# A change to a kernel

A Trainium2 kernel in Tile. Each change is traced through the code before it is run; then its result is given, and at the end why.

## The inputs

From the reference program:

~~~python
D_MODEL = 1024
BATCH = 1
SEQ = 1024
DEPTH = 1
MIX_WIDTH = D_MODEL
SGU_GROUPS = 4
SGU_CH = D_MODEL // 8
SGU_WIDTH = SGU_GROUPS * SGU_CH
CHUNK = 128
DIFF_HEADS = 4
DIFF_QK_DIM = D_MODEL // 16
DIFF_V_DIM = 2 * DIFF_QK_DIM
DIFF_QK_WIDTH = DIFF_HEADS * 2 * DIFF_QK_DIM
DIFF_WIDTH = DIFF_HEADS * DIFF_V_DIM
Q_BLOCK = 128
IN_WIDTH = 2 * SGU_WIDTH + 2 * DIFF_QK_WIDTH + DIFF_WIDTH
MEM_LEN = 256
MEM_HEADS = 4
MEM_HEAD_DIM = D_MODEL // MEM_HEADS
MEM_WIDTH = MEM_HEADS * MEM_HEAD_DIM
N_GROUPS = 4
EXPERTS_PER_GROUP = 8
N_EXPERTS = N_GROUPS * EXPERTS_PER_GROUP
TOP_K = 2
D_EXPERT = D_MODEL // 2
EXPERT_BLOCK = 128
RMS_EPS = 1e-6
LN_EPS = 1e-5
kernel_name = "hymba_sgu_diffattn_alibi_memxattn_hmoe"
_drawn_inputs = setup_inputs
def setup_inputs(seed: int = 0) -> dict:
    key = jax.random.key(seed)
    ks = jax.random.split(key, 32)
    L, D = DEPTH, D_MODEL
    f32 = jnp.float32
    def nrm(k, shape, scale):
        return jax.random.normal(k, shape, f32) * scale
    def gain(k, shape):
        return 1.0 + 0.05 * jax.random.normal(k, shape, f32)
    return {
        "x": jax.random.normal(ks[0], (BATCH, SEQ, D), f32),
        "mem": jax.random.normal(ks[1], (BATCH, MEM_LEN, D), f32),
        "norm_mix": gain(ks[2], (L, D)),
        "w_in": nrm(ks[3], (L, D, IN_WIDTH), D ** -0.5),
        "sgu_ln_g": gain(ks[4], (L, SGU_GROUPS, SGU_CH)),
        "sgu_ln_b": nrm(ks[5], (L, SGU_GROUPS, SGU_CH), 0.02),
        "sgu_w": nrm(ks[6], (L, SGU_GROUPS, CHUNK, CHUNK), CHUNK ** -0.5),
        "sgu_b": gain(ks[7], (L, SGU_GROUPS, CHUNK)),
        "lambda_q1": nrm(ks[8], (L, DIFF_QK_DIM), 0.1),
        "lambda_k1": nrm(ks[9], (L, DIFF_QK_DIM), 0.1),
        "lambda_q2": nrm(ks[10], (L, DIFF_QK_DIM), 0.1),
        "lambda_k2": nrm(ks[11], (L, DIFF_QK_DIM), 0.1),
        "diff_subln": gain(ks[12], (L, DIFF_V_DIM)),
        "w_out": nrm(ks[13], (L, MIX_WIDTH, D), MIX_WIDTH ** -0.5),
        "norm_xq": gain(ks[14], (L, D)),
        "norm_mem": gain(ks[15], (L, D)),
        "w_q_mem": nrm(ks[16], (L, D, MEM_WIDTH), D ** -0.5),
        "w_kv_mem": nrm(ks[17], (L, D, 2 * MEM_WIDTH), D ** -0.5),
        "w_o_mem": nrm(ks[18], (L, MEM_WIDTH, D), MEM_WIDTH ** -0.5),
        "norm_ffn": gain(ks[19], (L, D)),
        "w_router_group": nrm(ks[20], (L, D, N_GROUPS), D ** -0.5),
        "b_router_group": nrm(ks[21], (L, N_GROUPS), 0.01),
        "w_router_expert": nrm(ks[22], (L, D, N_EXPERTS), D ** -0.5),
        "b_router_expert": nrm(ks[23], (L, N_EXPERTS), 0.01),
        "w_gate": nrm(ks[24], (L, N_EXPERTS, D, D_EXPERT), D ** -0.5),
        "w_up": nrm(ks[25], (L, N_EXPERTS, D, D_EXPERT), D ** -0.5),
        "w_down": nrm(ks[26], (L, N_EXPERTS, D_EXPERT, D), D_EXPERT ** -0.5),
        "norm_final": gain(ks[27], (D,)),
    }
def setup_inputs(seed=0):
    import zlib
    import numpy as np
    out = dict(_drawn_inputs(seed))
    spreads = {}
    factors = {'sgu_ln_b': 5.135,
     'lambda_k1': 6.537,
     'lambda_q2': 6.65,
     'norm_xq': 4.556,
     'norm_mem': 4.337,
     'b_router_group': 64.0,
     'b_router_expert': 44.244,
     'norm_ffn': 4.809}
    for name, (base, spread) in spreads.items():
        noise = np.random.default_rng([zlib.crc32(name.encode()), seed]).standard_normal(out[name].shape)
        drawn = base * np.exp(spread * noise) if base else spread * noise
        out[name] = __import__('jax').numpy.asarray(drawn.astype(out[name].dtype))
    for name, factor in factors.items():
        out[name] = (out[name] * factor).astype(out[name].dtype)
    return out
~~~

## The kernel

This version passes the check below. Parts that the changes do not touch are left out, as marked.

~~~python
import math
from contextlib import ExitStack
import concourse.bass as bass
import concourse.tile as tile
from concourse import mybir
from concourse.masks import make_identity
F32 = mybir.dt.float32
F32R = mybir.dt.float32r
I32 = mybir.dt.int32
AF = mybir.ActivationFunctionType
OP = mybir.AluOpType
AX = mybir.AxisListType
PSUM = bass.MemoryType.PSUM
DRAM = bass.MemoryType.DRAM
S = 1024
D = 1024
KT = 8
H = 512
NE = 32
# ... lines 20 to 26 stand in the diff
    def run(self, *gens):
        live = [[g, 0.0] for g in gens]
        while live:
# ... lines 30 to 50 left out
                live.remove(pick)
def tile_layer(tc, a, out):
    nc = tc.nc
# ... lines 54 to 59 stand in the diff
    mm = nc.tensor.matmul
    tt = nc.vector.tensor_tensor
    red = nc.vector.tensor_reduce
    def unit(name, shape, dt=F32):
        return up.tile(shape, dt, name=name, tag="u", bufs=NU)
    def half(name, shape=(128, H), dt=F32):
        return up.tile(list(shape), dt, name=name, tag="v", bufs=NV)
    def ps1(name="ps"):
        return psum.tile([128, 512], F32, name=name, tag="ps", bufs=4)
    def ps2(name="pd"):
        return psum.tile([128, 1024], F32, name=name, tag="pd", bufs=2)
    def mm3(o, sh, sl, mh, ml, start, stop):
        mm(o, sh, mh, start=start, stop=False)
        mm(o, sh, ml, start=False, stop=False)
        mm(o, sl, mh, start=False, stop=stop)
    def split(hi, lo, src):
        nc.scalar.copy(hi, src)
        nc.vector.tensor_sub(lo, src, hi.bitcast(F32))
# ... lines 78 to 96 stand in the diff
    make_identity(nc, ident)
    ones = cp.tile([128, 128], F32, name="ones")
    nc.vector.memset(ones, 1.0)
    def col(name, n=KT):
        t = cp.tile([128, n], F32, name="c_" + name)
        nc.sync.dma_start(t, a[name])
        return t
    def row(t, ap, n):
# ... lines 105 to 111 stand in the diff
    plan = []
    def add_cols(w, c0):
        plan.append((w[:, c0:c0 + 128], 8))
# ... lines 115 to 135 stand in the diff
        add_cols(a["w_q_mem"], f * 128)
# ... lines 137 to 143 stand in the diff
            for w in (wg, wu):
                for q in range(4):
                    plan.append((w[e, q * 256:(q + 1) * 256, :], 2))
        if e > 0:
            for k in range(4):
                plan.append((wd[e - 1, k * 128:(k + 1) * 128, :], 1))
    raws, parts = {}, {}
    ptr = {"load": 0, "split": 0, "use": 0}
    ahead = {"load": 3, "split": 1}
    def pump():
        while ptr["load"] < min(len(plan), ptr["use"] + ahead["load"]):
            j = ptr["load"]
            src, k = plan[j]
            raw = unit("raw", [128, 1024])
            nc.sync.dma_start(raw.rearrange("p (k c) -> p k c", k=k), src.rearrange("(k p) c -> p k c", p=128))
            raws[j] = raw
            ptr["load"] += 1
        while ptr["split"] < min(ptr["load"], ptr["use"] + ahead["split"]):
            j = ptr["split"]
            raw = raws.pop(j)
            hi = unit("whi", [128, 1024], F32R)
            lo = unit("wlo", [128, 1024], F32R)
            split(hi, lo, raw)
            parts[j] = (hi, lo)
            ptr["split"] += 1
    def take():
        j = ptr["use"]
        ptr["use"] += 1
# ... lines 172 to 227 stand in the diff
            yield 1.3, 0.0
# ... lines 229 to 236 stand in the diff
                wh, wl = take()
                for t in range(2):
# ... lines 239 to 289 stand in the diff
            p = ps1("pp")
            hs = slice(h * H, (h + 1) * H)
            for k in range(KT):
                mm3(p, wh[:, k], wl[:, k], hTh[k][:, hs], hTl[k][:, hs], k == 0, k == KT - 1)
                if k % 2 and k < 7:
                    yield 1.28, 0.0
            evac(h, p)
            yield 1.28, 0.0
    def proj_p(evac):
        w = [take() for _ in range(2)]
        for t2 in range(4):
            p = ps1("pp")
            for j in range(2):
                ts = slice((2 * t2 + j) * 128, (2 * t2 + j + 1) * 128)
                for k in range(KT):
                    wh, wl = w[k // 4]
                    mm3(p[:, j * 256:(j + 1) * 256], hTh[k][:, ts], hTl[k][:, ts], wh[:, k % 4], wl[:, k % 4],
                        k == 0, k == KT - 1)
                    if k == 3:
                        yield 1.3, 0.0
# ... lines 310 to 316 stand in the diff
    def attn_consts():
        for i, n in enumerate(("lambda_q1", "lambda_k1", "lambda_q2", "lambda_k2")):
            row(lam4[:, i], a[n], 64)
        nc.sync.dma_start(subg, a["diff_subln"])
        for i in range(2):
            nc.vector.scalar_tensor_tensor(lam4[:, 2 * i], lam4[:, 2 * i], 1.0, lam4[:, 2 * i + 1], op0=OP.mult,
                                           op1=OP.mult, accum_out=lam[:, i:i + 1])
        nc.scalar.activation(lam[:, 2:4], lam[:, 0:2], AF.Exp)
        nc.vector.scalar_tensor_tensor(lam[:, 0:1], lam[:, 2:3], 0.8 - 0.6 * math.exp(-0.0), lam[:, 3:4],
# ... lines 326 to 338 stand in the diff
            if t2 % 2 == 0:
# ... lines 340 to 350 stand in the diff
        bias = unit("bias", [128, S])
        nc.gpsimd.iota(bias, pattern=[[-1, S]], base=896, channel_multiplier=1, allow_small_or_imprecise_dtypes=True)
        nc.gpsimd.tensor_scalar(bias, bias, -slope, 0.0, op0=OP.mult, op1=OP.add)
        nc.gpsimd.affine_select(bias, bias, pattern=[[-1, S]], compare_op=OP.is_ge, fill=NEG, base=896,
                                channel_multiplier=1)
        ot = unit("ot", [128, S])
        A, ready = {}, {}
        def score(i):
# ... lines 359 to 361 left out
            pr = []
            for m in range(2):
# ... lines 364 to 369 left out
                nc.vector.tensor_tensor_reduce(out=pe[:, :nk], in0=s[:, :nk], in1=bias[:, 896 - q0:1024],
                                               scale=1.0, scalar=NEG, op0=OP.add, op1=OP.max,
# ... lines 372 to 378 left out
            nc.vector.reciprocal(stt[:, 6:8], stt[:, 4:6])
            tt(stt[:, 7:8], stt[:, 7:8], lam[:, 0:1], op=OP.mult)
            nc.gpsimd.tensor_scalar(pr[1][:, :nk], pr[1][:, :nk], stt[:, 7:8], 0.0, op0=OP.mult, op1=OP.add)
            nc.vector.scalar_tensor_tensor(pr[0][:, :nk], pr[0][:, :nk], stt[:, 6:7], pr[1][:, :nk],
                                           op0=OP.mult, op1=OP.subtract)
            A[i] = pr[0]
            merge.t += 0
            ready[i] = merge.t + 0.00125 * nk + 2.5 + 0.006 * nk
            yield 0.00125 * nk + 0.1, 0.3 + 0.001 * nk
        def wait(t):
            return max(0.0, t - merge.t)
        def av(g):
            yield 0.0, wait(ready[2 * g + 1])
            po = ps1("po")
            nkb = 2 * g + 2
            for b2 in range(0, nkb, 2):
                pt = ps1("pt")
                last = b2 == nkb - 2
# ... lines 397 to 419 left out
            nc.scalar.copy(ot[:, g * 256:(g + 1) * 256], po[:, :256])
        order = [score(0), score(1), score(2), av(0), score(3), score(4), av(1), score(5), score(6), av(2), score(7),
                 av(3)]
        for s in order:
            for x in s:
                yield x
        if hd % 2:
# ... lines 427 to 441 stand in the diff
        w = unit("sgw", [128, 2, 4, 128])
        nc.sync.dma_start(w[:, 0], a["sgu_wT"].rearrange("g s t -> s g t"))
        nc.gpsimd.affine_select(w[:, 0], w[:, 0], pattern=[[0, 4], [1, 128]], compare_op=OP.is_ge, fill=0.0, base=0,
                                channel_multiplier=-1)
        lg = sm.tile([128, 8], F32, name="lngb")
        nc.sync.dma_start(lg[:, 0:4], a["sgu_ln_g"])
        nc.sync.dma_start(lg[:, 4:8], a["sgu_ln_b"])
        row(w[:, 1].rearrange("p g t -> p (g t)"), a["sgu_b"], 512)
        sg["w"], sg["g"] = w, lg
    def sgu_bias():
# ... lines 452 to 454 left out
        for g in range(4):
            nc.vector.scalar_tensor_tensor(w[:, 1, g], pb[:, g * 128:(g + 1) * 128], lg[:, 4 + g:5 + g], w[:, 1, g],
                                           op0=OP.mult, op1=OP.add)
    def sgu(pr):
        w, lg = sg["w"], sg["g"]
        v = []
        bs = sm.tile([128, 8, 2, 6], F32, name="bs")
        mv = sm.tile([128, 8, 2, 2], F32, name="mv")
        rs = sm.tile([128, 8, 2], F32, name="rs")
        def evac(t2, p):
# ... lines 465 to 472 stand in the diff
                    nc.vector.bn_aggr(mv[:, 2 * t2 + t, g], bs[:, 2 * t2 + t, g])
        for x in proj_p(evac):
# ... lines 475 to 484 stand in the diff
                        nc.vector.tensor_scalar(x, x, mv[:, t, g2, 0:1], rs[:, t, g2:g2 + 1], op0=OP.subtract,
# ... lines 486 to 492 stand in the diff
                    mm(p[:, t * 128:(t + 1) * 128], v[h][:, t, g], w[:, 0, gg], start=True, stop=True)
                sp = half("sp", (128, 4, 128))
                nc.vector.scalar_tensor_tensor(sp, p.rearrange("p (t c) -> p t c", t=4), lg[:, gg:gg + 1],
# ... lines 496 to 554 stand in the diff
            q = unit("qmh", [128, 2, H], F32R), unit("qml", [128, 2, H], F32R)
            for d in range(2):
                wh, wl = w[d]
                p = ps1("pp")
                for k in range(KT):
# ... lines 560 to 573 stand in the diff
        kk = unit("kmhl", [128, 2, 2, 256], F32R)
        split(kk[:, 0], kk[:, 1], kr)
        vr = half("kr", (128, 2, 256))
        nc.sync.dma_start(vr, vmd[:, :, hd * 256:(hd + 1) * 256])
# ... lines 578 to 587 stand in the diff
                ts = slice(t * 128, (t + 1) * 128)
                for d in range(2):
                    mm3(s[:, t * 256:(t + 1) * 256], qh[:, d, ts], ql[:, d, ts], kk[:, 0, d], kk[:, 1, d],
                        d == 0, d == 1)
                if t == 1:
                    yield 1.3, 0.0
            mx = sm.tile([128, 12], F32, name="mx", bufs=2)
            s3 = s.rearrange("p (t k) -> p t k", t=4)
            red(mx[:, 0:4], s3, axis=AX.X, op=OP.max, negate=True)
            pe = unit("pe", [128, 4, 256])
            for t in range(4):
                nc.scalar.activation(pe[:, t], s3[:, t], AF.Exp, bias=mx[:, t:t + 1], accum_out=mx[:, 4 + t:5 + t])
            nc.vector.reciprocal(mx[:, 8:12], mx[:, 4:8])
# ... lines 601 to 608 stand in the diff
                p = ps1("pt")
                for t in range(4):
                    nc.tensor.transpose(p[:, t * 128:(t + 1) * 128], pe[:, t, b * 128:(b + 1) * 128], ident)
                x = unit("pthl", [128, 2, H], F32R)
                split(x[:, 0], x[:, 1], p)
                pt.append(x)
            yield 0.9, 2.0
            for d in range(2):
                p = ps1("po")
                ds_ = slice(d * 128, (d + 1) * 128)
                for b in range(2):
                    mm3(p, vk[:, 0, b, ds_], vk[:, 1, b, ds_], pt[b][:, 0], pt[b][:, 1], b == 0, b == 1)
                o = unit("om", [128, 2, H], F32R)
# ... lines 622 to 633 stand in the diff
    desc = cp.tile([128, 8], F32, name="desc")
    wr = cp.tile([128, KT, 64], F32, name="wr36")
    rb = cp.tile([128, 36], F32, name="rb")
    Mc = cp.tile([128, 9, NE], F32, name="Mc")
    Mx = cp.tile([128, 8, 2, NE], F32, name="Mx")
    rk = cp.tile([128, 8, 2], F32, name="rk")
    ws = cp.tile([128, 8, 2], F32, name="wsel")
    tab = cp.tile([128, 2, NE], F32, name="tab")
    idx = cp.tile([128, NE], I32, name="idx")
    gfb = {}
    def route_consts():
        nc.gpsimd.affine_select(tri, ones, pattern=[[1, 128]], compare_op=OP.is_gt, fill=0.0, base=0,
                                channel_multiplier=-1)
        nc.gpsimd.iota(iot, pattern=[[1, 128]], base=0, channel_multiplier=0, allow_small_or_imprecise_dtypes=True)
        nc.gpsimd.iota(tok1, pattern=[[128, 8]], base=1, channel_multiplier=1, allow_small_or_imprecise_dtypes=True)
        nc.gpsimd.iota(desc, pattern=[[-1, 8]], base=8, channel_multiplier=0, allow_small_or_imprecise_dtypes=True)
        nc.vector.memset(wr, 0.0)
        nc.sync.dma_start(wr[:, :, 0:4], a["w_router_group"].rearrange("(k p) c -> p k c", p=128))
        nc.sync.dma_start(wr[:, :, 4:36], a["w_router_expert"].rearrange("(k p) c -> p k c", p=128))
        for k in range(KT):
            nc.vector.tensor_scalar(wr[:, k, 0:36], wr[:, k, 0:36], gffn[:, k:k + 1], None, op0=OP.mult)
        row(rb[:, 0:4], a["b_router_group"], 4)
        row(rb[:, 4:36], a["b_router_expert"], 32)
        nc.vector.memset(Mc[:, 0], 0.0)
    def route(hf, lt, r3):
        N = 4
        T = slice(4 * hf, 4 * hf + 4)
        def tl(name, *sh):
            return sm.tile([128] + list(sh), F32, name="r_" + name)
# ... lines 663 to 688 left out
        red(el, el4, axis=AX.X, op=OP.add)
        m1, o1 = top(el, 8, "a")
        nc.vector.scalar_tensor_tensor(el, o1, NEG, el, op0=OP.mult, op1=OP.add)
        m2, o2 = top(el, 8, "b")
        ex = tl("ex", N)
        tt(ex, m2, m1, op=OP.subtract)
# ... lines 695 to 703 left out
        pr = ps1()
# ... lines 705 to 707 left out
        red(gs, ge, axis=AX.X, op=OP.add)
# ... lines 709 to 740 left out
        nc.vector.tensor_scalar(tmp, src, 0.0, 8192.0, op0=OP.is_equal, op1=OP.mult)
# ... lines 742 to 744 left out
    def mem_out(hf):
        hs = slice(hf * H, (hf + 1) * H)
        rows = [unit("rows", [128, D]) for _ in range(4)]
        plg = ps1("plg")
        pend = []
        def tail(f, x2):
            mm(plg[:64], wr[:, f], x2, start=(f == 0), stop=(f == KT - 1))
            pt = ps1("pt")
            for t in range(4):
# ... lines 754 to 787 stand in the diff
            rr = slice(hf * H + t * 128, hf * H + (t + 1) * 128)
            nc.sync.dma_start(x2d[rr, :], rows[t])
        yield 2.0, 3.0
        for x in route(hf, lt, c[:, 0:4]):
            yield x
        if hf == 1:
            to_index(idx, tab[:, 0], Mc[:, 0])
        for t in range(4):
            rr = slice(hf * H + t * 128, hf * H + (t + 1) * 128)
            tr = unit("trow", [128, D])
            nc.vector.scalar_tensor_tensor(tr, rows[t], c[:, t:t + 1], gfb["t"], op0=OP.mult, op1=OP.mult)
            nc.sync.dma_start(td[rr, :], tr)
    def seq(*gens):
        for g in gens:
            for x in g:
                yield x
# ... lines 804 to 827 stand in the diff
        nc.gpsimd.memset(t, 0.0)
    ahead["load"], ahead["split"] = 24, 7
    def gather(e):
        x = xg[e % 2]
        nc.gpsimd.indirect_dma_start(out=x, out_offset=None, in_=td[:, :],
                                     in_offset=bass.IndirectOffsetOnAxis(ap=idx[:, e:e + 1], axis=0),
                                     bounds_check=S - 1, oob_is_err=False)
    xts = {}
    def x_t(e):
        x = xg[e % 2]
        px = ps2("px")
# ... lines 839 to 842 left out
        xts[e] = (xh, xl)
    hts = {}
    def gate_up(e):
        xh, xl = xts.pop(e)
        gu = []
        for w in range(2):
            p = ps1("pgu")
            for q in range(4):
                wh, wl = take()
                for k2 in range(2):
                    k = 2 * q + k2
                    ks = slice(k * 128, (k + 1) * 128)
# ... lines 855 to 858 left out
        tt(hh, hh, gu[1], op=OP.mult)
# ... lines 860 to 868 left out
    def down(e):
        x = hts.pop(e)
        py = ps2("py")
        for k in range(4):
            wh, wl = take()
            ks = slice(k * 128, (k + 1) * 128)
# ... lines 875 to 878 left out
        nc.scalar.activation(y, py, AF.Copy, scale=tab[:, 1, e:e + 1])
# ... lines 880 to 913 left out
    with tc.If(nr > 0):
        pre = [op.tile([128, NE], F32, name="pre%d" % i) for i in range(2)]
# ... lines 916 to 938 left out
        nc.vector.tensor_reduce(ob, big, axis=AX.X, op=OP.add)
# ... lines 940 to 967 left out
        with tc.For_i(0, nr, 1) as b:
# ... lines 969 to 978 left out
            px = ps2()
            for k in range(KT):
                nc.tensor.transpose(px[:, k * 128:(k + 1) * 128], x[:, k * 128:(k + 1) * 128], ident)
            xt = xg[1]
            nc.vector.tensor_copy(xt, px)
            gu = []
            for w in (wg, wu):
                p = ps1()
                for q in range(4):
                    raw = unit("oraw", [128, 2, 512])
# ... lines 989 to 1003 left out
            for k in range(4):
                raw = unit("oraw", [128, 1024])
# ... lines 1006 to 1010 left out
            nc.scalar.activation(y, py, AF.Copy, scale=wt[:, 0:1])
            nc.gpsimd.indirect_dma_start(out=x2d[:, :], out_offset=bass.IndirectOffsetOnAxis(ap=ix[:, 0:1], axis=0),
                                         in_=y, in_offset=None, bounds_check=S - 1, oob_is_err=False,
                                         compute_op=OP.add)
    gfin = unit("gfin", [128, D])
    row(gfin, a["norm_final"], D)
    for t in range(8):
        rr = slice(t * 128, (t + 1) * 128)
# ... lines 1019 to 1027 stand in the diff
def _arrays(inp):
    import numpy as np
    c = np.ascontiguousarray
# ... lines 1031 to 1033 left out
    r["memT"] = c(f["mem"][0].T)
# ... lines 1035 to 1065 left out
~~~

## The check

Each version is built for the chip and then run in the instruction-level simulator with its race detector on. The run must end, and the outputs must be finite and agree with the reference within bounds. A version can fail by a data race, a semaphore race, a deadlock, NaN or inf, wrong values, a read of memory that it has not written, or a refusal by the build. The simulator fills memory that was never written with NaN and refuses most reads of bytes that still belong to an earlier tile. Tile gives a tile its slot at its first write; tiles of one tag take their slots in the order in which the code first writes them, while other ready work may be reordered; a deadlock over slots is found when the kernel is built.

## Change 1, to the kernel above

~~~diff
--- before.py
+++ after.py
@@ -20,7 +20,7 @@
 NOV = 16
 NEG = -1.0e30
 NU = 43
-NV = 6
+NV = 7
 class Merge:
     def __init__(self):
         self.t = 0.0
@@ -54,6 +54,7 @@
     ctx = ExitStack()
     cp = ctx.enter_context(tc.tile_pool(name="consts", bufs=1))
     up = ctx.enter_context(tc.tile_pool(name="units", bufs=1))
+    sm = ctx.enter_context(tc.tile_pool(name="small", bufs=1))
     psum = ctx.enter_context(tc.tile_pool(name="psum", bufs=1, space=PSUM))
     dram = ctx.enter_context(tc.tile_pool(name="dram", bufs=1, space=DRAM))
     merge = Merge()
@@ -78,19 +79,15 @@
     def split_s(hi, lo, src, s):
         nc.scalar.activation(hi, src, AF.Copy, scale=s)
         nc.vector.scalar_tensor_tensor(lo, src, s, hi.bitcast(F32), op0=OP.mult, op1=OP.subtract)
-    def rfac(dst, src, n, eps):
-        nc.vector.tensor_scalar(dst, src, 1.0 / n, eps, op0=OP.mult, op1=OP.add)
-        nc.scalar.activation(dst, dst, AF.Sqrt)
-        nc.vector.reciprocal(dst, dst)
-    def rfac_n(dst, src, n, eps, w):
-        v, q = w
+    def rsq(dst, src, n, eps, name):
+        w = sm.tile([128, 3] + list(dst.shape[1:]), F32, name="w_" + name, bufs=2)
+        v, t, y = w[:, 0], w[:, 1], w[:, 2]
         nc.vector.tensor_scalar(v, src, 1.0 / n, eps, op0=OP.mult, op1=OP.add)
-        nc.scalar.activation(dst, v, AF.Sqrt)
-        nc.vector.reciprocal(dst, dst)
-        tt(q, dst, dst, op=OP.mult)
-        tt(q, q, v, op=OP.mult)
-        nc.vector.tensor_scalar(q, q, -0.5, 1.5, op0=OP.mult, op1=OP.add)
-        tt(dst, dst, q, op=OP.mult)
+        nc.vector.tensor_scalar(y.bitcast(I32), v.bitcast(I32), -0.5, 1597463007.0, op0=OP.mult, op1=OP.add)
+        for i in range(3):
+            nc.vector.scalar_tensor_tensor(t, y, -0.5, y, op0=OP.mult, op1=OP.mult)
+            tt(t, t, v, op=OP.mult)
+            nc.vector.scalar_tensor_tensor(dst if i == 2 else y, t, 1.5, y, op0=OP.add, op1=OP.mult)
     def bc(x, shape):
         return x.to_broadcast(shape)
     ident = cp.tile([128, 128], F32, name="ident")
@@ -105,7 +102,7 @@
         nc.sync.dma_start(t, bass.AP(tensor=ap.tensor, offset=ap.offset, ap=[[0, 128], [1, n]]))
     kmd = dram.tile([128, KT, 256], F32, name="kmd")
     vmd = dram.tile([128, 2, D], F32, name="vmd")
-    mixd = dram.tile([512, S], F32, name="mixd")
+    mixd = dram.tile([896, S], F32, name="mixd")
     x1d = dram.tile([D, S], F32, name="x1d")
     x2d = dram.tile([S, D], F32, name="x2d")
     td = dram.tile([S, D], F32, name="td")
@@ -115,21 +112,21 @@
     def add_pair(w, c0):
         for q in range(2):
             plan.append((w[q * 512:(q + 1) * 512, c0:c0 + 256], 4))
+    w_in = a["w_in"]
     for c in range(8):
         add_cols(a["w_kv_mem"], c * 128)
-    for h in range(2):
-        for q in range(4):
-            plan.append((a["w_kv_mem"][q * 256:(q + 1) * 256, D + h * 512:D + (h + 1) * 512], 2))
-    w_in = a["w_in"]
+    for p in range(2):
+        add_pair(w_in, 512 + 256 * p)
+        add_cols(w_in, 256 * p)
+        add_cols(w_in, 256 * p + 128)
     for hd in range(4):
         add_cols(w_in, 1024 + 128 * hd)
         add_cols(w_in, 1536 + 128 * hd)
         if hd % 2 == 0:
             add_pair(w_in, 2048 + 128 * hd)
-    for p in range(2):
-        add_pair(w_in, 512 + 256 * p)
-        add_cols(w_in, 256 * p)
-        add_cols(w_in, 256 * p + 128)
+    for h in range(2):
+        for q in range(4):
+            plan.append((a["w_kv_mem"][q * 256:(q + 1) * 256, D + h * 512:D + (h + 1) * 512], 2))
     for f in range(8):
         add_cols(a["w_out"], f * 128)
     for f in range(8):
@@ -137,7 +134,6 @@
     for h in range(2):
         for f in range(8):
             add_cols(a["w_o_mem"], f * 128)
-    moe0 = len(plan)
     wg, wu, wd = a["w_gate"], a["w_up"], a["w_down"]
     for e in range(NE + 1):
         if e < NE:
@@ -172,56 +168,55 @@
         pump()
         k = plan[j][1]
         return [t.rearrange("p (k c) -> p k c", k=k) for t in parts.pop(j)]
-    memt, mh, ml = [], [], []
     gmem = col("norm_mem")
-    for q in range(2):
-        m = unit("memt", [128, 4, 256])
-        nc.sync.dma_start(m, a["memT"][q * 512:(q + 1) * 512, :].rearrange("(k p) t -> p k t", p=128))
-        memt.append(m)
-        if q == 0:
-            pump()
-    for q in range(2):
-        mh.append(unit("mh", [128, 4, 256], F32R))
-        ml.append(unit("ml", [128, 4, 256], F32R))
-        for k in range(4):
-            split_s(mh[q][:, k], ml[q][:, k], memt[q][:, k], gmem[:, 4 * q + k:4 * q + k + 1])
+    memt, mhl = [], []
+    def load_mem():
+        memt.clear()
+        for q in range(2):
+            m = unit("memt", [128, 4, 256])
+            nc.sync.dma_start(m, a["memT"][q * 512:(q + 1) * 512, :].rearrange("(k p) t -> p k t", p=128))
+            memt.append(m)
+    def split_mem():
+        mhl.clear()
+        for q in range(2):
+            mhl.append((unit("mh", [128, 4, 256], F32R), unit("ml", [128, 4, 256], F32R)))
+            for k in range(4):
+                split_s(mhl[q][0][:, k], mhl[q][1][:, k], memt[q][:, k], gmem[:, 4 * q + k:4 * q + k + 1])
+    load_mem()
+    pump()
     gmix = col("norm_mix")
     gxq = col("norm_xq")
     gffn = col("norm_ffn")
-    hTh = [None] * KT
-    hTl = [None] * KT
+    split_mem()
     mrow = cp.tile([128, 256], F32, name="mrow")
-    mcol = cp.tile([128, 6], F32, name="mcol")
-    km = [unit("km", [128, 4, 256]) for _ in range(2)]
+    mcol = cp.tile([128, 2], F32, name="mcol")
     def mem_stats():
-        macc = half("macc", (128, 256))
+        macc = half("macc", (128, 2, 256))
         for q in range(2):
             msq = unit("msq", [128, 4, 256])
             nc.scalar.activation(msq, memt[q], AF.Square)
-            if q == 0:
-                red(macc, msq.rearrange("p k t -> p t k"), axis=AX.X, op=OP.add)
-            else:
-                m2 = half("m2", (128, 256))
-                red(m2, msq.rearrange("p k t -> p t k"), axis=AX.X, op=OP.add)
-                tt(macc, macc, m2, op=OP.add)
+            red(macc[:, q], msq.rearrange("p k t -> p t k"), axis=AX.X, op=OP.add)
         yield 0.0, 6.0
         pm = ps1()
         for t in range(2):
-            mm(pm[:, 2 * t:2 * t + 2], macc[:, t * 128:(t + 1) * 128], ones[:, 0:2], start=True, stop=True)
-        rfac_n(mcol[:, 0:2], pm[:, 0:4:2], D, 1e-6, (mcol[:, 2:4], mcol[:, 4:6]))
-        yield 0.4, 4.0
+            for q in range(2):
+                mm(pm[:, 2 * t:2 * t + 2], macc[:, q, t * 128:(t + 1) * 128], ones[:, 0:2], start=(q == 0),
+                   stop=(q == 1))
+        rsq(mcol, pm[:, 0:4:2], D, 1e-6, "m")
+        yield 0.4, 2.0
         pr = ps1()
         for t in range(2):
             nc.tensor.transpose(pr[:, t * 128:(t + 1) * 128], bc(mcol[:, t:t + 1], [128, 128]), ident)
         nc.scalar.copy(mrow, pr[:, :256])
         yield 0.2, 0.0
     def mem_k():
+        km = [unit("km", [128, 4, 256]) for _ in range(2)]
         for c in range(8):
             wh, wl = take()
             p = ps1("pmk")
             for k in range(KT):
                 q, r = divmod(k, 4)
-                mm3(p[:, :256], wh[:, k], wl[:, k], mh[q][:, r], ml[q][:, r], k == 0, k == KT - 1)
+                mm3(p[:, :256], wh[:, k], wl[:, k], mhl[q][0][:, r], mhl[q][1][:, r], k == 0, k == KT - 1)
                 if k == 3:
                     yield 1.3, 0.0
             nc.scalar.copy(km[c // 4][:, c % 4], p[:, :256])
@@ -229,8 +224,9 @@
         for q in range(2):
             nc.gpsimd.tensor_tensor(km[q], km[q], bc(mrow[:, None, :], [128, 4, 256]), op=OP.mult)
             nc.sync.dma_start(kmd[:, 4 * q:4 * q + 4, :], km[q])
-        km.clear()
     def mem_v():
+        load_mem()
+        split_mem()
         for h in range(2):
             p = [ps1("pmv") for _ in range(2)]
             for q in range(4):
@@ -239,51 +235,53 @@
                     for k2 in range(2):
                         k = 2 * q + k2
                         ts = slice(t * 128, (t + 1) * 128)
-                        mm3(p[t], mh[k // 4][:, k % 4, ts], ml[k // 4][:, k % 4, ts], wh[:, k2], wl[:, k2],
-                            k == 0, k == KT - 1)
+                        mh, ml = mhl[k // 4]
+                        mm3(p[t], mh[:, k % 4, ts], ml[:, k % 4, ts], wh[:, k2], wl[:, k2], k == 0, k == KT - 1)
                     yield 1.3, 0.0
             for t in range(2):
                 vm = half("vm")
                 nc.scalar.activation(vm, p[t], AF.Copy, scale=mcol[:, t:t + 1])
                 nc.sync.dma_start(vmd[:, t, h * 512:(h + 1) * 512], vm)
-    xcol = cp.tile([128, 24], F32, name="xcol")
+    hTh = [None] * KT
+    hTl = [None] * KT
+    xcol = cp.tile([128, 8], F32, name="xcol")
+    rx = []
     def x_prep():
-        xts = []
-        xacc = unit("xacc", [128, S])
+        xacc = [unit("xacc", [128, S]) for _ in range(2)]
         for k in range(KT):
             xt = unit("xt", [128, S])
             nc.sync.dma_start(xt, a["xT"][k * 128:(k + 1) * 128, :])
-            xts.append(xt)
-            yield 0.0, 1.3
-        yield 0.0, 3.0
-        for k in range(KT):
-            if k == 0:
-                nc.scalar.activation(xacc, xts[k], AF.Square)
+            hTh[k] = unit("hTh", [128, S], F32R)
+            hTl[k] = unit("hTl", [128, S], F32R)
+            split_s(hTh[k], hTl[k], xt, gmix[:, k:k + 1])
+            e = (0, 0, 1, 1, 0, 1, 0, 0)[k]
+            if k in (0, 2):
+                nc.scalar.activation(xacc[e], xt, AF.Square)
             else:
                 sq = unit("xsq", [128, S])
-                nc.scalar.activation(sq, xts[k], AF.Square)
-                (nc.gpsimd if k % 2 else nc.vector).tensor_tensor(xacc, xacc, sq, op=OP.add)
-            yield 0.0, 1.8
-        yield 0.0, 2.0
+                nc.scalar.activation(sq, xt, AF.Square)
+                (nc.vector, nc.gpsimd)[e].tensor_tensor(xacc[e], xacc[e], sq, op=OP.add)
+            yield 0.0, 2.4
+        yield 0.0, 1.0
         px = ps1()
         for t in range(KT):
-            mm(px[:, 2 * t:2 * t + 2], xacc[:, t * 128:(t + 1) * 128], ones[:, 0:2], start=True, stop=True)
-        rfac_n(xcol[:, 0:8], px[:, 0:16:2], D, 1e-6, (xcol[:, 8:16], xcol[:, 16:24]))
-        yield 1.7, 4.0
-        rx = unit("rx", [128, S])
+            for e in range(2):
+                mm(px[:, 2 * t:2 * t + 2], xacc[e][:, t * 128:(t + 1) * 128], ones[:, 0:2], start=(e == 0),
+                   stop=(e == 1))
+        rsq(xcol, px[:, 0:16:2], D, 1e-6, "x")
+        yield 1.7, 2.0
+        rx.append(unit("rx", [128, S]))
         for h in range(2):
             pr = ps1()
             for t in range(4):
                 nc.tensor.transpose(pr[:, t * 128:(t + 1) * 128], bc(xcol[:, 4 * h + t:4 * h + t + 1], [128, 128]),
                                     ident)
-            nc.scalar.copy(rx[:, h * H:(h + 1) * H], pr)
+            nc.scalar.copy(rx[0][:, h * H:(h + 1) * H], pr)
             yield 0.5, 0.6
-        for k in range(KT):
-            (nc.gpsimd if k % 2 else nc.vector).tensor_tensor(xts[k], xts[k], rx, op=OP.mult)
-            hTh[k] = unit("hTh", [128, S], F32R)
-            hTl[k] = unit("hTl", [128, S], F32R)
-            split_s(hTh[k], hTl[k], xts[k], gmix[:, k:k + 1])
-            yield 0.0, 1.5
+    def scaled(h, p):
+        q = half("pr")
+        tt(q, p, rx[0][:, h * H:(h + 1) * H], op=OP.mult)
+        return q
     def proj_t(evac):
         wh, wl = take()
         for h in range(2):
@@ -310,7 +308,6 @@
                 if j:
                     evac(t2, p)
                 yield 1.3, 0.0
-    sm = ctx.enter_context(tc.tile_pool(name="small", bufs=1))
     lam4 = sm.tile([128, 4, 64], F32, name="lam4")
     lam = cp.tile([128, 4], F32, name="lam")
     subg = cp.tile([128, 1], F32, name="subg")
@@ -326,13 +323,18 @@
                                        op0=OP.add, op1=OP.subtract)
     qk = {}
     vv = {}
+    done = set()
+    def until(key):
+        if key not in done:
+            yield 0.0, lambda: key in done
     def proj_qk(hd):
         qk[hd] = [unit(n, [128, S], F32R) for n in ("qh", "ql", "kh", "kl")]
         qh, ql, kh, kl = qk[hd]
-        for x in proj_t(lambda h, p: split_s(qh[:, h * H:(h + 1) * H], ql[:, h * H:(h + 1) * H], p, 0.125)):
+        for x in proj_t(lambda h, p: split_s(qh[:, h * H:(h + 1) * H], ql[:, h * H:(h + 1) * H], scaled(h, p), 0.125)):
             yield x
-        for x in proj_t(lambda h, p: split(kh[:, h * H:(h + 1) * H], kl[:, h * H:(h + 1) * H], p)):
+        for x in proj_t(lambda h, p: split(kh[:, h * H:(h + 1) * H], kl[:, h * H:(h + 1) * H], scaled(h, p))):
             yield x
+        done.add(("qk", hd))
     def proj_v(pr):
         vv[pr] = ([], [])
         def evac(t2, p):
@@ -340,11 +342,17 @@
                 vv[pr][0].append(unit("vh", [128, 4, 256], F32R))
                 vv[pr][1].append(unit("vl", [128, 4, 256], F32R))
             o = 2 * (t2 % 2)
-            p3 = p.rearrange("p (t c) -> p t c", t=2)
-            split(vv[pr][0][-1][:, o:o + 2], vv[pr][1][-1][:, o:o + 2], p3)
+            for t in range(2):
+                split_s(vv[pr][0][-1][:, o + t], vv[pr][1][-1][:, o + t], p[:, t * 256:(t + 1) * 256],
+                        xcol[:, 2 * t2 + t:2 * t2 + t + 1])
         for x in proj_p(evac):
             yield x
+        done.add(("v", pr))
     def attn(hd):
+        for x in until(("qk", hd)):
+            yield x
+        for x in until(("v", hd // 2)):
+            yield x
         qh, ql, kh, kl = qk.pop(hd)
         vs = slice((hd % 2) * 128, (hd % 2 + 1) * 128)
         slope = 2.0 ** (-8.0 * (hd + 1) / 4)
@@ -427,15 +435,31 @@
             vv.pop(hd // 2)
         osq = unit("osq", [128, S])
         nc.scalar.activation(osq, ot, AF.Square)
-        yield 0.0, 2.0
+        if hd < 3:
+            done.add(("attn", hd))
+        yield 0.0, 1.5
+        pq = ps1("pq")
+        for t in range(KT):
+            mm(pq[:, 2 * t:2 * t + 2], osq[:, t * 128:(t + 1) * 128], ones[:, 0:2], start=True, stop=True)
+        oc = sm.tile([128, 8], F32, name="oc", bufs=2)
+        rsq(oc, pq[:, 0:16:2], 128 * 0.64, 1e-6 / 0.64, "o")
+        yield 0.9, 2.0
+        if hd == 3:
+            mix[7] = (unit("mixh", [128, S], F32R), unit("mixl", [128, S], F32R))
         for h in range(2):
-            pq = ps1("pq")
+            pr = ps1("pq")
             hs = slice(h * H, (h + 1) * H)
-            mm(pq, ones, osq[:, hs], start=True, stop=True)
-            rfac(osq[:, hs], pq, 128 * 0.64, 1e-6 / 0.64)
-            nc.vector.scalar_tensor_tensor(ot[:, hs], ot[:, hs], subg[:, 0:1], osq[:, hs], op0=OP.mult, op1=OP.mult)
-            yield 0.9, 0.0
-        nc.sync.dma_start(mixd[128 * hd:128 * (hd + 1), :], ot)
+            for t in range(4):
+                nc.tensor.transpose(pr[:, t * 128:(t + 1) * 128], bc(oc[:, 4 * h + t:4 * h + t + 1], [128, 128]), ident)
+            nc.vector.scalar_tensor_tensor(ot[:, hs], ot[:, hs], subg[:, 0:1], pr, op0=OP.mult, op1=OP.mult)
+            if hd == 3:
+                split(mix[7][0][:, hs], mix[7][1][:, hs], ot[:, hs])
+            yield 0.45, 0.0
+        if hd < 3:
+            nc.sync.dma_start(mixd[512 + 128 * hd:640 + 128 * hd, :], ot)
+            done.add(("mixd", hd))
+        else:
+            done.add(("attn", 3))
     mix = {}
     sg = {}
     def sgu_consts():
@@ -465,8 +489,9 @@
             if t2 % 2 == 0:
                 v.append(unit("v", [128, 4, 2, 128]))
             o = 2 * (t2 % 2)
-            nc.scalar.activation(v[-1][:, o:o + 2].rearrange("p t g c -> p t (g c)"),
-                                 p.rearrange("p (t c) -> p t c", t=2), AF.Gelu)
+            for t in range(2):
+                nc.scalar.activation(v[-1][:, o + t].rearrange("p g c -> p (g c)"), p[:, t * 256:(t + 1) * 256],
+                                     AF.Gelu, scale=xcol[:, 2 * t2 + t:2 * t2 + t + 1])
             for t in range(2):
                 for g in range(2):
                     nc.vector.bn_stats(bs[:, 2 * t2 + t, g], v[-1][:, o + t, g])
@@ -475,10 +500,10 @@
             yield x
         us = [unit("u", [128, S]) for _ in range(2)]
         for g in range(2):
-            for x in proj_t(lambda h, p: nc.scalar.activation(us[g][:, h * H:(h + 1) * H], p, AF.Gelu)):
+            for x in proj_t(lambda h, p: nc.scalar.activation(us[g][:, h * H:(h + 1) * H], scaled(h, p), AF.Gelu)):
                 yield x
             if g == 0:
-                rfac(rs, mv[:, :, :, 1], 1.0, 1e-5)
+                rsq(rs.rearrange("p t g -> p (t g)"), mv.rearrange("p t g s -> p (t g) s")[:, :, 1], 1.0, 1e-5, "ln")
                 for t in range(KT):
                     for g2 in range(2):
                         x = v[t // 4][:, t % 4, g2]
@@ -486,7 +511,6 @@
                                                 op1=OP.mult)
         for g in range(2):
             gg = 2 * pr + g
-            mix[gg] = (unit("mixh", [128, S], F32R), unit("mixl", [128, S], F32R))
             for h in range(2):
                 p = ps1()
                 for t in range(4):
@@ -496,59 +520,75 @@
                                                bc(w[:, 1, None, gg], [128, 4, 128]), op0=OP.mult, op1=OP.add)
                 hs = slice(h * H, (h + 1) * H)
                 tt(us[g][:, hs], us[g][:, hs], sp.rearrange("p t c -> p (t c)"), op=OP.mult)
-                split(mix[gg][0][:, hs], mix[gg][1][:, hs], us[g][:, hs])
                 yield 0.85, 0.0
-    def load_mix(hd):
+            nc.sync.dma_start(mixd[128 * gg:128 * (gg + 1), :], us[g])
+    def load_mix(k):
         raw = unit("mraw", [128, S])
-        nc.sync.dma_start(raw, mixd[128 * hd:128 * (hd + 1), :])
-        mix[4 + hd] = (unit("mixh", [128, S], F32R), unit("mixl", [128, S], F32R))
-        split(mix[4 + hd][0], mix[4 + hd][1], raw)
+        nc.sync.dma_start(raw, mixd[128 * k:128 * (k + 1), :])
+        mix[k] = (unit("mixh", [128, S], F32R), unit("mixl", [128, S], F32R))
+        split(mix[k][0], mix[k][1], raw)
     h2 = {}
     acc = {}
     r2 = {}
-    def colsum(key, src, first):
-        if first:
-            acc[key] = half("acc")
-            nc.scalar.activation(acc[key], src, AF.Square)
+    def colsum(key, src, f):
+        sq = half("acc" if f == 0 else "sq")
+        nc.scalar.activation(sq, src, AF.Square)
+        if f == 0:
+            acc[key] = [sq]
+        elif f < KT - 1:
+            nc.gpsimd.tensor_tensor(acc[key][0], acc[key][0], sq, op=OP.add)
         else:
-            sq = half("sq")
-            nc.scalar.activation(sq, src, AF.Square)
-            nc.gpsimd.tensor_tensor(acc[key], acc[key], sq, op=OP.add)
+            acc[key].append(sq)
+    def colsum_out(key, p):
+        for t in range(4):
+            for i, q in enumerate(acc[key]):
+                mm(p[:, 2 * t:2 * t + 2], q[:, t * 128:(t + 1) * 128], ones[:, 0:2], start=(i == 0), stop=(i == 1))
     def out_proj():
+        for k in range(4):
+            load_mix(k)
+        for hd in range(3):
+            for x in until(("mixd", hd)):
+                yield x
+            load_mix(4 + hd)
         for f in range(KT):
             x1 = unit("x1", [128, S])
             nc.sync.dma_start(x1, a["xT"][f * 128:(f + 1) * 128, :])
             wh, wl = take()
             h2[f] = (unit("h2h", [128, S], F32R), unit("h2l", [128, S], F32R))
-            for h in range(2):
+            p = [ps1("pp") for _ in range(2)]
+            ks = [(k, h) for h in range(2) for k in range(8)] if f else \
+                [(k, h) for h in range(2) for k in range(7)] + [(7, 0), (7, 1)]
+            for k, h in ks:
+                if k == 7:
+                    for x in until(("attn", 3)):
+                        yield x
                 hs = slice(h * H, (h + 1) * H)
-                p = ps1("pp")
-                for j in range(KT):
-                    k = (j + 4) % 8
-                    mm3(p, wh[:, k], wl[:, k], mix[k][0][:, hs], mix[k][1][:, hs], j == 0, j == KT - 1)
-                tt(x1[:, hs], x1[:, hs], p, op=OP.add)
-                split_s(h2[f][0][:, hs], h2[f][1][:, hs], x1[:, hs], gxq[:, f:f + 1])
-                colsum(h, x1[:, hs], f == 0)
-                yield 5.1, 0.0
+                mm3(p[h], wh[:, k], wl[:, k], mix[k][0][:, hs], mix[k][1][:, hs], k == 0, k == KT - 1)
+                if k in (1, 3, 5):
+                    yield 1.28, 0.0
+                if k == 7:
+                    tt(x1[:, hs], x1[:, hs], p[h], op=OP.add)
+                    split_s(h2[f][0][:, hs], h2[f][1][:, hs], x1[:, hs], gxq[:, f:f + 1])
+                    colsum(h, x1[:, hs], f)
+                    yield 1.28, 0.0
             nc.sync.dma_start(x1d[f * 128:(f + 1) * 128, :], x1)
         mix.clear()
     def r2_rows(h):
-        c = sm.tile([128, 12], F32, name="r2c", bufs=2)
+        c = sm.tile([128, 4], F32, name="r2c", bufs=2)
         p = ps1()
-        for t in range(4):
-            mm(p[:, 2 * t:2 * t + 2], acc[h][:, t * 128:(t + 1) * 128], ones[:, 0:2], start=True, stop=True)
-        rfac_n(c[:, 0:4], p[:, 0:8:2], D / 256.0, 1e-6 * 256.0, (c[:, 4:8], c[:, 8:12]))
-        yield 0.9, 3.5
+        colsum_out(h, p)
+        rsq(c, p[:, 0:8:2], D / 256.0, 1e-6 * 256.0, "r")
+        yield 0.9, 2.0
         pr = ps1()
         for t in range(4):
             nc.tensor.transpose(pr[:, t * 128:(t + 1) * 128], bc(c[:, t:t + 1], [128, 128]), ident)
         r2[h] = half("r2")
         nc.scalar.copy(r2[h], pr)
+        done.add(("r2", h))
         yield 0.45, 0.0
     qm = {}
     om = {}
-    odone = set()
-    def proj_qm(hd, pre=None):
+    def proj_qm(hd):
         w = [take() for _ in range(2)]
         for h in range(2):
             hs = slice(h * H, (h + 1) * H)
@@ -560,14 +600,14 @@
                     mm3(p, wh[:, k], wl[:, k], h2[k][0][:, hs], h2[k][1][:, hs], k == 0, k == KT - 1)
                     if k % 2 and k < 7:
                         yield 1.28, 0.0
-                if pre and h == 0 and d == 0:
-                    for x in pre:
-                        yield x
+                for x in until(("r2", h)):
+                    yield x
                 qf = half("qf")
                 tt(qf, p, r2[h], op=OP.mult)
                 split(q[0][:, d], q[1][:, d], qf)
                 yield 1.28, 0.0
             qm[hd, h] = q
+            done.add(("qm", hd, h))
     def mem_attn(hd):
         kr = half("kr", (128, 2, 256))
         nc.sync.dma_start(kr, kmd[:, 2 * hd:2 * hd + 2, :])
@@ -578,10 +618,10 @@
         vk = unit("vmhl", [128, 2, 2, 256], F32R)
         split(vk[:, 0], vk[:, 1], vr)
         yield 0.0, 0.0
-        P = {}
+        P, rdy = {}, {}
         def score(h):
-            while (hd, h) not in qm:
-                yield 0.0, lambda: (hd, h) in qm
+            for x in until(("qm", hd, h)):
+                yield x
             qh, ql = qm.pop((hd, h))
             s = ps2("ps_m")
             for t in range(4):
@@ -601,8 +641,10 @@
             for t in range(4):
                 nc.vector.tensor_scalar(pe[:, t], pe[:, t], mx[:, 8 + t:9 + t], None, op0=OP.mult)
             P[h] = pe
-            yield 1.3, 5.5
+            rdy[h] = merge.t + 6.5
+            yield 1.3, 0.0
         def values(h):
+            yield 0.0, max(0.0, rdy[h] - merge.t)
             pe = P.pop(h)
             pt = []
             for b in range(2):
@@ -622,12 +664,9 @@
                 split(o[:, 0], o[:, 1], p)
                 om[2 * hd + d, h] = o
                 yield 1.3, 0.0
-            odone.add((hd, h))
-        for h in range(2):
-            for x in score(h):
-                yield x
-            for x in values(h):
-                yield x
+            done.add(("om", hd, h))
+        for x in seq(score(0), score(1), values(0), values(1)):
+            yield x
     tri = cp.tile([128, 128], F32, name="tri")
     iot = cp.tile([128, 128], F32, name="iot")
     tok1 = cp.tile([128, 8], F32, name="tok1")
@@ -754,34 +793,41 @@
                 nc.tensor.transpose(pt[:, t * 128:(t + 1) * 128], x2[:, t * 128:(t + 1) * 128], ident)
             for t in range(4):
                 nc.scalar.copy(rows[t][:, f * 128:(f + 1) * 128], pt[:, t * 128:(t + 1) * 128])
-        open_ = []
-        for f in range(KT):
-            wh, wl = take()
-            p = ps1("pp")
-            x2 = half("x2")
-            nc.sync.dma_start(x2, x1d[f * 128:(f + 1) * 128, hs])
-            for k in range(KT):
-                if k == 6 and (3, hf) not in odone:
-                    yield 0.0, lambda: (3, hf) in odone
+        def fin(f, p, x2):
+            tt(x2, x2, p, op=OP.add)
+            colsum(("x2", hf), x2, f)
+            if pend:
+                tail(*pend.pop())
+            pend.append((f, x2))
+        grp = {}
+        todo = [(f, 0, 8) for f in range(KT)]
+        if hf == 0:
+            todo = [(0, 0, 6), (1, 0, 6), (0, 6, 8), (1, 6, 8)] + todo[2:]
+        for f, k0, k1 in todo:
+            if k0 == 0:
+                x2 = half("x2")
+                nc.sync.dma_start(x2, x1d[f * 128:(f + 1) * 128, hs])
+                grp[f] = (take(), ps1("pp"), x2)
+            (wh, wl), p, x2 = grp[f]
+            for k in range(k0, k1):
+                if k == 6:
+                    for x in until(("om", 3, hf)):
+                        yield x
                 o = om[k, hf]
                 mm3(p, wh[:, k], wl[:, k], o[:, 0], o[:, 1], k == 0, k == KT - 1)
                 if k in (1, 3, 5):
                     yield 1.28, 0.0
-            tt(x2, x2, p, op=OP.add)
-            colsum(("x2", hf), x2, f == 0)
-            if pend:
-                tail(*pend.pop())
-            pend.append((f, x2))
-            yield 2.6, 0.0
+            if k1 == 8:
+                fin(f, p, x2)
+                yield 1.28, 0.0
         for k in range(KT):
             om.pop((k, hf))
         yield 0.0, 0.8
         tail(*pend.pop())
         pr = ps1()
-        for t in range(4):
-            mm(pr[:, 2 * t:2 * t + 2], acc["x2", hf][:, t * 128:(t + 1) * 128], ones[:, 0:2], start=True, stop=True)
-        c = sm.tile([128, 12], F32, name="r3c", bufs=2)
-        rfac_n(c[:, 0:4], pr[:, 0:8:2], D, 1e-6, (c[:, 4:8], c[:, 8:12]))
+        colsum_out(("x2", hf), pr)
+        c = sm.tile([128, 4], F32, name="r3c", bufs=2)
+        rsq(c, pr[:, 0:8:2], D, 1e-6, "r")
         lt = half("lt", (64, H))
         nc.scalar.copy(lt, plg[:64])
         for t in range(4):
@@ -804,24 +850,21 @@
     def now(f, *args):
         f(*args)
         yield 0.0, 0.0
-    merge.run(mem_stats(), seq(mem_k(), mem_v()), x_prep())
+    sgu_consts()
     attn_consts()
-    merge.run(seq(proj_qk(0), proj_v(0)))
-    merge.run(attn(0), proj_qk(1))
-    merge.run(attn(1), seq(proj_qk(2), proj_v(1)))
-    sgu_consts()
-    merge.run(attn(2), seq(proj_qk(3), now(sgu_bias)))
-    merge.run(attn(3), sgu(0))
-    route_consts()
-    merge.run(sgu(1), seq(*[now(load_mix, hd) for hd in range(4)]))
-    merge.run(out_proj())
-    merge.run(proj_qm(0, pre=seq(r2_rows(0), r2_rows(1))))
+    merge.run(mem_stats(), x_prep(), mem_k())
+    merge.run(now(sgu_bias), seq(sgu(0), sgu(1), proj_qk(0), proj_v(0)))
+    merge.run(seq(*[attn(hd) for hd in range(4)]),
+              seq(proj_qk(1), until(("attn", 0)), proj_qk(2), proj_v(1), until(("attn", 1)), proj_qk(3), mem_v(),
+                  out_proj()), now(route_consts))
+    merge.run(seq(r2_rows(0), r2_rows(1)), proj_qm(0))
     for hd in range(3):
         merge.run(mem_attn(hd), proj_qm(hd + 1))
     h2.clear()
     gfb["t"] = unit("gfb", [128, D])
     row(gfb["t"], a["norm_ffn_row"], D)
     merge.run(mem_attn(3), mem_out(0))
+    ahead["load"] = 20
     merge.run(mem_out(1))
     xg = [unit("xg", [128, D]) for i in range(2)]
     for t in xg:
@@ -1019,9 +1062,9 @@
         xf = unit("xf", [128, D])
         nc.sync.dma_start(xf, x2d[rr, :])
         sq = unit("xfs", [128, D])
-        rr4 = op.tile([128, 4], F32, name="rfin", bufs=4)
+        rr4 = op.tile([128, 2], F32, name="rfin", bufs=4)
         nc.scalar.activation(sq, xf, AF.Square, accum_out=rr4[:, 0:1])
-        rfac_n(rr4[:, 1:2], rr4[:, 0:1], D, 1e-6, (rr4[:, 2:3], rr4[:, 3:4]))
+        rsq(rr4[:, 1:2], rr4[:, 0:1], D, 1e-6, "f")
         nc.vector.scalar_tensor_tensor(sq, xf, rr4[:, 1:2], gfin, op0=OP.mult, op1=OP.mult)
         nc.scalar.dma_start(out[rr, :], sq)
     ctx.close()
~~~

### Trace

1. Hunks in order.
- `NV` 6 to 7, tag "v", +2 KiB per partition. Pool `sm` opens earlier.
- `rfac`, `rfac_n` become `rsq`: bit-pattern seed, three Newton steps, scratch `w_*` in `sm`.
- `mixd` grows to 896 rows. The weight plan is reordered.
- mem: `load_mem`, `split_mem`, wider `macc`, `km` made in `mem_k`; `mem_v` reloads.
- x: `hTh/hTl` are split from unnormalised x; `rx` and `xcol` scale the projection outputs.
- `done`/`until` gates. The attention tail uses column sums and transposes; head 3 stays in SBUF as `mix[7]`.
- SGU output goes to `mixd`; `out_proj` opens two banks; `colsum` keeps two tiles; memory attention is reordered; `mem_out` opens groups 0 and 1 together.
- Schedule calls change; the final norm uses `rsq`.

2. `rsq`. The seed is `bits * -0.5 + 1597463007` on int32 views. The Trainium skill's VectorE page says integers convert to fp32 and are exact only below 2^24, so bits near 1.06e9 round by tens of units. Is that too coarse? It is about 1e-5 relative, far below the seed's own few percent. Each step forms `t = -0.5*y*y`, `t*v`, `(t+1.5)*y`. Error goes about 3e-2, 2e-3, 5e-6, then fp32 level. Iteration 2 writes `dst`, while `y` is scratch. v is positive because of eps. Values close.

3. Shapes. `mcol` is [128,2] against `pm[:, 0:4:2]`; `xcol` is [128,8] against `px[:, 0:16:2]`; `rs` viewed as 16 columns matches `mv` viewed "p (t g) s" at s=1, whose strides 4 and 2 merge. `rr4[:, 1:2]` needs w of [128,3,1]. Each first operation reads at most one PSUM tensor. All agree.

4. Column sums. For `pm`, t is outer and q inner, start at q=0 and stop at q=1. Does the next t's start clear an open group? The previous t's group has closed, so only bits are cleared and its data stays. `px` and `colsum_out` have the same nesting. `colsum`: f=0 makes `acc[key]=[sq]`, f=1..6 add into it, f=7 appends, so i is 0 and 1. Eight squares are counted.

5. Plan against takes. mem_k takes 8. Per p: pair (2), two columns, matching `sgu`'s `proj_p` then two `proj_t`. Then heads: qk0, v0, qk1, qk2, v1, qk3. Then 8 row tiles for `mem_v`, 8 for `out_proj`. The second generator keeps exactly that order and attention takes none. w_q_mem and w_o_mem follow. Closed.

6. Scaling. `proj_t` output is feature by token, multiplied by the row factor `rx[0]`; 0.125 still applies in `split_s`. `proj_p` output is token by feature, scaled by `xcol[:, 2*t2+t]`, and t2, t match the token slice `(2*t2+j)*128`. Gelu takes `scale=xcol[...]`, so the factor is applied before the function. Every reader of the unnormalised `hTh` is one of these. `xacc`: k=0 initialises e=0, k=2 initialises e=1, k=1 has e=0 and k=3 has e=1, so no accumulator is read before it is written.

7. `mixd` rows. SGU writes 128*gg for 0..3; heads 0..2 write 512, 640, 768 up to 896. `load_mix(k)` reads 128*k for 0..6. Head rows are read after `until(("mixd", hd))`, set after the DMA is issued in code; SGU rows come from the earlier run. `mix[7]` is split before `done.add(("attn", 3))`, and k=7 waits for it. Closed.

8. `out_proj` f=0: (0..6, h0), (0..6, h1), then (7,0), (7,1), in two PSUM tiles; start k=0, stop k=7. Banks under tag "ps" (4): two held here, `po` and `pt` in attention. Can `pt` starve? Each is evacuated before the next, so one rotating bank suffices. The attention tail has `pq` then `pr`, after `po` is copied out. `mem_v` also holds two. In `mem_out(0)`: two "pp", and `plg`, whose first write is in `tail`; `values` then uses one or two at a time. Closed for printed uses; part of `av` is left out.

9. Generator gates. attn(0) needs qk0 and v0, done in the prior run. proj_qk(2) waits on attn 0, proj_qk(3) on attn 1, attn(3) on qk3: no cycle. proj_qm waits on r2, whose generator runs beside it. `mem_out(0)` waits on ("om",3,0), produced by `values(0)`, which comes after `score(0)` and `score(1)` and so needs qm(3,0) and qm(3,1), both already done. No Python-level cycle.

10. Units, 43 slots. After a take: current 2, next split 2, raws 2, so 6; with two takes held, 8. attn(0) with proj_qk(1): hT 16, rx 1, qk0 4, vv0 4, bias and ot 2, A and pe up to 4, qk1 4, weights 6, total 41. Fits.

11. attn(1) with proj_v(1): 17 + qk1 4 + vv0 4 + 2 + qk2 4 + weights 8 = 39, plus A 2 to 4, plus vv1 2 then 4. Can it exceed 43? Yes if attn(1) is still deep in its scores when `vh` is first written. The earlier version had the same set less `rx`. The gate opens at `done.add(("attn", hd))`, before attn(0)'s tail, so the projection leads by some 5 µs. proj_qk(2) costs about 20 µs of PE time before that write, and attention has its own PE work and waits, so attn(1) should be near its end, with A small. The merge code is left out, so this stays an open risk.

12. Later peaks. attn(2) with proj_qk(3): 17+4+4+2+4+4+6 = 41. Out projection at f=7: mix 16, h2 16, x1 1 or 2, weights 6, about 40. mem_attn(2) with proj_qm(3), last `om`: h2 16, om 12, vk 1, qm 4, pt 2, weights 8 = 43, exactly the limit; `kk` and both `pe` are dead by then. mem_out(1) with load 20: raws 19, split 4, om 8, rows 4, gfb 1, trow 1 = 37. All fit.

13. Halves, 7 slots. `mem_out(0)`: x2 for f=0,1,2, acc, sq, about 5. r2_rows: acc 4, r2 2, qf 1 = 7 at most, and each acc pair frees as its matmuls finish. Closed.

14. Space: units 176128 and halves 14336 make 190464 bytes of about 212992. Printed constants come near 9.5 KB; `sm` and `op` are partly left out, so the total cannot be formed. Growth is about 2 KiB plus roughly 1 KB of `w_*` and `oc`.

15. Operands: `ot * subg * pr` has one PSUM input, SBUF output; `gpsimd` adds touch only SBUF. `mrow` is read by mem_k only after its eight chunks, about 20 µs in merge time, well after `mem_stats` writes it.

16. No certain fault was found. The riskiest new access is the first write of `vh` in proj_v(1) with `rx` still live; the attention's draining A tiles would close it, a timing matter. Next comes SBUF space. The forecast is a pass, with a slot deadlock as the main alternative.

Verdict before the run: it passes the check (chance of passing: 69 in 100).

### Result

The version deadlocked.

~~~text
DeadlockException: Deadlock detected!
Tile p1_2743 (needed by I-2744, InstCustomDveAnt from kernel.py::378) is waiting for a slot of tag 'u' of pool 'units' (bufs=43); all of that tag's slots are held by bias_2385, hTh_169, hTh_210, hTh_251, hTh_307, hTh_352, hTh_393, hTh_434, hTh_475, hTl_170, hTl_211, hTl_252, hTl_308, hTl_353, hTl_394, hTl_435, hTl_476, kh_1826, kh_2313, kl_1827, kl_2314, ot_2391, p0_2578, p0_2719, qh_1824, qh_2311, ql_1825, ql_2312, raw_2622, raw_2628, rx_547, vh_1641, vh_1749, vh_2698, vl_1642, vl_1750, vl_2699, whi_2474, whi_2624, whi_2630, wlo_2475, wlo_2625, wlo_2631.
Tile ps_s_2787 (needed by I-2788, InstMatmult from kernel.py::73) is waiting for a slot of tag 'pd' of pool 'psum' (bufs=2); all of that tag's slots are held by ps_s_2736, ps_s_2764.
If the tiles on a line above must be live at the same time, raise bufs= for their tag or give some of them another tag.
  line 1106, in kernel: nc = _build(arrays)
  line 1100, in _build: with tile.TileContext(nc, schedule_with_timeline_sim=True) as tc:
~~~

## Trying a fix

Step 11 found this as an open risk. In the message `p1_2743` needs a 44th unit beside `rx_547`, `vh_2698`, `vl_2699`, three `whi`/`wlo` pairs and two raws; line two's `pd` wait follows. `proj_v(1)` must start after `("attn", 1)`, keeping the plan order.

~~~diff
--- before.py
+++ after.py
@@ -856,5 +856,5 @@
     merge.run(now(sgu_bias), seq(sgu(0), sgu(1), proj_qk(0), proj_v(0)))
     merge.run(seq(*[attn(hd) for hd in range(4)]),
-              seq(proj_qk(1), until(("attn", 0)), proj_qk(2), proj_v(1), until(("attn", 1)), proj_qk(3), mem_v(),
+              seq(proj_qk(1), until(("attn", 0)), proj_qk(2), until(("attn", 1)), proj_v(1), proj_qk(3), mem_v(),
                   out_proj()), now(route_consts))
     merge.run(seq(r2_rows(0), r2_rows(1)), proj_qm(0))
~~~

Beside `attn(1)` now stand 17 + 4 + 4 + 2 + 4 + 6 = 37 units plus about 4 score tiles; `vh` and `vl` come after `vv.pop(0)`. No gate cycle arises: `attn(2)` waits on `("v", 1)`, which needs only `attn(1)`. `attn(2)` beside `proj_qk(3)` reaches 41 or 42, like the first head pair, which was scheduled. Left-out tiles of `av`, the later 43-unit peak and the SBUF total are the risks, outweighed by the counts. Chance of passing: 72 in 100.

The patched version passed the check.

The run confirms that the new order fits 43 slots and exposes no later fault; it was not run on a chip. The patch cures the fault for the check, giving up the overlap of `proj_v(1)` with the scores and values of attn(1); only that head's tail can still run beside it. "needs only `attn(1)`" is short: `proj_qk(2)` also precedes `proj_v(1)`. "about 4 score tiles" rests partly on left-out lines. Moving the `until(("v", hd // 2))` gate into `av` could let the scores of attn(2) run beside `proj_v(1)`.

## Why change 1 failed

A unit slot comes free only after its tile's last use. A new tile may wait for one, but the build deadlocks when no holder can reach its last use until the waiting tile, or one ordered behind it, is written. Here the open score needs `p1_2743`, and the second `vh` of `proj_v(1)` comes behind it in the tag's order. Before the change, `proj_v(1)` also ran beside attn(1), but without a lasting `rx`, and `merge.run` finished all of attn(0) before proj_qk(2) began. The change added the tile and opened the gate at `("attn", 0)`, ahead of that head's tail.

On a chip. The build stops while the instructions are being ordered, so no program exists and nothing reaches a chip.

The trace in hindsight. Step 11 named the right place and the right sum, then played it down with "attn(1) should be near its end, with A small". That rested on estimated time: no printed gate made `proj_v(1)` wait for attn(1). A small A did not help either, because an open score still has its own two tiles to write. The lasting `rx` and the earlier start of proj_qk(2) were the differences to weigh against the earlier schedule. Step 16 ranked this first among the risks and still forecast a pass. Step 9 found no cycle between generators, which holds, but it does not cover slots. The exact interleaving depends on left-out merge and score lines; the printed gates and the count already allowed the overflow. The patched version moved one gate, and the later peaks of step 12 raised no second deadlock.

To carry over. When a change adds a tile that stays live in a nearly full tag and replaces separate runs with gates, sum the slots at each gate with the consumer in mid-step, including the tile it must still write. If the sum passes `bufs`, check that some holder can reach its last use without the waiting tile or any tile behind it. If none can, change the order with a gate, raise `bufs`, or use another tag; a rough estimate of time does not settle it.
